# A change to a kernel

A Trainium2 kernel in raw Bass. Each change is traced through the code before it is run; then its result is given, and at the end why.

## The inputs

From the reference program:

~~~python
D_MODEL = 1024
BATCH = 1
SEQ = 256
DEPTH = 2
N_MIXERS = 2
N_SSM_LAYERS = (DEPTH + 1) // 2
N_ATTN_LAYERS = DEPTH // 2
SSM_WIDTH = D_MODEL
SSM_GROUP = 16
SSM_GROUPS = SSM_WIDTH // SSM_GROUP
SSM_STATE = 64
DT_MIN = 1e-3
DT_MAX = 1e-1
HEAD_DIM = 128
N_HEADS = D_MODEL // HEAD_DIM
ATTN_WIDTH = N_HEADS * HEAD_DIM
ROT_DIM = HEAD_DIM // 4
ROPE_THETA = 500000.0
MOBA_BLOCK = 256
MOBA_TOPK = 3
Q_CHUNK = 128
NORM_EPS = 1e-6
MLA_HEADS = 8
MLA_NOPE = 64
MLA_ROPE = 32
MLA_V = 64
MLA_Q_RANK = 256
MLA_KV_RANK = 128
Q_BLOCK = 128
CONV_CH = 512
CONV_WIDTH = 31
RET_HEADS = 4
RET_DK = 128
RET_DV = 256
RET_CHUNK = 128
FFN_HIDDEN = -(-8 * D_MODEL // (3 * 256)) * 256
N_BRANCH = 3
ROPE_BASE = 10000.0
EPS = 1e-6
IN_SPLITS = (MLA_Q_RANK, MLA_KV_RANK, MLA_ROPE, 2 * CONV_CH,
             RET_HEADS * RET_DK, RET_HEADS * RET_DK, RET_HEADS * RET_DV, RET_HEADS * RET_DV,
             N_BRANCH * D_MODEL)
_drawn_inputs = setup_inputs
def setup_inputs(seed=0):
    out = dict(first_inputs(seed))
    for name, value in second_inputs(seed + 1).items():
        if name != "x":
            out[name + "_2"] = value
    return out
def setup_inputs(seed=0):
    import zlib
    import numpy as np
    out = dict(_drawn_inputs(seed))
    spreads = {}
    factors = {'norm_g': 3.538,
     'ssm_a_re': 43.493,
     'ssm_b_glu': 8.0,
     'attn_q_gain': 8.0,
     'attn_k_gain': 8.0,
     'ln_ffn_post_2': 16.783,
     'mla_q_norm_2': 21.819,
     'mla_kv_norm_2': 8.0,
     'conv_ln_g_2': 22.512,
     'conv_ln_b_2': 23.856,
     'ret_gn_g_2': 27.552,
     'ln_mix_post_2': 8.0,
     'ln_ffn_pre_2': 3.658,
     'conv_b_dw_2': 8.0,
     'ret_decay_logits_2': 29.72}
    for name, (base, spread) in spreads.items():
        noise = np.random.default_rng([zlib.crc32(name.encode()), seed]).standard_normal(out[name].shape)
        drawn = base * np.exp(spread * noise) if base else spread * noise
        out[name] = __import__('jax').numpy.asarray(drawn.astype(out[name].dtype))
    for name, factor in factors.items():
        out[name] = (out[name] * factor).astype(out[name].dtype)
    return out
~~~

## The kernel

This version passes the check below. Parts that the changes do not touch are left out, as marked.

~~~python
import math
from contextlib import ExitStack
import numpy as np
import concourse.bass as bass
from concourse import mybir
F32 = mybir.dt.float32
F32R = mybir.dt.float32r
I32 = mybir.dt.int32
ALU = mybir.AluOpType
ACT = mybir.ActivationFunctionType
AX = mybir.AxisListType.X
P = 128
SEQ = 256
TT = SEQ // P
D = 1024
DT = D // P
# ... lines 17 to 21 left out
PARTS = 4
PQ = Q // PARTS
PCOLS = D // PARTS
JB = P // NSUB
GB = GROUPS // PARTS // JB
# ... lines 27 to 37 left out
FCH = 256
FFN_F = HT // 2 - 1
R, R0 = 6, 4
AHEAD = R - 2
SLOT = 1024
WHOLE = 16
# ... lines 44 to 46 left out
def weight_plan():
# ... lines 48 to 52 left out
    add("ssm_in.", 4, 512, DT)
    add("glu.", 2, 512, DT)
    add("ssm_out.", 2, 512, DT)
    for i in ATTN_ORDER:
        chunks.append((f"attn_in.{i}", 512, [(k, 2) for k in range(0, DT, 2)]))
    add("attn_out.", 2, 512, DT)
    for l in range(DEPTH2):
        add(f"L{l}.lat.", 1, QR + KVR + ROPE, DT)
        add(f"L{l}.glu.", 2, 512, DT)
        add(f"L{l}.uq.", 2, 384, QR // P)
        add(f"L{l}.ukv.", 2, 512, KVR // P)
        add(f"L{l}.ret.", 6, 512, DT)
        add(f"L{l}.gate.", 6, 512, DT)
        add(f"L{l}.mla_o.", 2, 512, 4)
        add(f"L{l}.ret_o.", 2, 512, DT)
        add(f"L{l}.conv_o.", 2, 512, 4)
        add(f"L{l}.out.", 2, 512, DT)
        add(f"L{l}.ffn.", HID // FCH, 2 * FCH, DT)
# ... lines 71 to 93 left out
NORMS = ["hn", "h1"] + [f"L{l}.{n}" for l in range(DEPTH2) for n in ("h", "h2")]
# ... lines 95 to 121 left out
def build(nc, stream, consts, x_in, ssm_ab, ssm_ldt, ssm_bc, rows, qk_gain, positions, decay, conv_p, lat_gain, out):
# ... lines 123 to 125 left out
    slots[a:a + DT] = [slots[n] for n in (a, a + 1, b, b + 1, a + 2, b + 2, a + 3, b + 3)]
    a, b = table["attn_out.0"]["first"], table["attn_out.1"]["first"]
    slots[a:a + DT] = [slots[n + k] for k in range(DT // 2) for n in (a, b)]
    for name, c in table.items():
        at = [n for n, x in enumerate(slots) if x["chunk"] == name]
        c["start"], c["end"] = at[0], at[-1] + 1
        c["par"] = 0 if WHOLE // 2 <= c["first"] < WHOLE else c["index"] % 2
    tiled = ["glu.0", "glu.1", "ssm_out.1", "attn_out.0", "attn_out.1"] + [f"L{l}.{n}.1" for l in range(DEPTH2) for n in ("conv_o", "out", "down")]
    tiled = {name: n + 1 for n, name in enumerate(tiled)}
    u_scr = nc.dram_tensor("u_scratch", [PARTS * JB, SEQ, GB * GROUP], F32, kind="Internal").ap()
    y_scr = nc.dram_tensor("y_scratch", [PARTS * JB, SEQ, GB * GROUP], F32, kind="Internal").ap()
    ctx = ExitStack()
    with ctx:
# ... lines 139 to 148 left out
        with ExitStack() as s0:
            c_alt = sb("c_mats_alt", [P, 4, PQ, SUB * GROUP], F32, s0)
            f0 = sb("hn_F", [P, DT, SEQ], F32, s0)
        w_hi = sb("weights_hi", [P, R, SLOT], F32R)
        place = [n % R0 if n < WHOLE else (n - WHOLE) % R for n in range(NS)]
        loads = [place[:n + 1].count(place[n]) for n in range(NS)]
        before = [max((m for m in range(n) if place[m] == place[n]), default=None) for n in range(NS)]
        def low(n, cols):
            return w_lo[:, place[n], cols]
# ... lines 158 to 171 left out
        with ExitStack() as s0:
            toep = sb("toeplitz", [P, 2, SUB, PCOLS], F32, s0)
        f_hi = sb("act_F_hi", [P, DT, SEQ], F32R)
        f_lo = sb("act_F_lo", [P, DT, SEQ], F32R)
        with ExitStack() as s1:
            uT = sb("u_T", [P, TT, D], F32, s1)
            zT = sb("z_T", [P, TT, D], F32, s1)
# ... lines 179 to 189 left out
            col_rows = sb("column_rows", [2 * DT, P], F32, s1)
            cols_F = sb("columns", [P, 2 * DT], F32, s1)
            d_pat = sb("d_pattern", [P, DT, GROUP], F32, s1)
# ... lines 193 to 204 left out
            gelu_w = sb("scan_more", [P, TT, PCOLS], F32, s1)
# ... lines 206 to 208 left out
            yT = hT
# ... lines 210 to 266 left out
        x_in4 = [sem(f"x_in{k}") for k in range(DT // 2)]
# ... lines 268 to 275 left out
        y_hi_made, y_lo_made = sem("y_hi_made"), sem("y_lo_made")
        y_landed = [sem(f"y_landed{k}") for k in range(PARTS)]
# ... lines 278 to 396 left out
        dve_steps = sem("dve_steps")
# ... lines 398 to 405 left out
        def stats_of(name, n):
            if name not in stat_cols:
                stat_cols[name] = (sum(k for _, k in stat_cols.values()), n)
            a = stat_cols[name][0]
            return stat[:, a:a + n]
# ... lines 411 to 464 left out
        halves = [slice(h * (D // 2), (h + 1) * (D // 2)) for h in range(2)]
# ... lines 466 to 472 left out
        def _(pe):
# ... lines 474 to 488 left out
            def wait_turned(n):
                if n > DT // 2:
                    pe.wait_ge(turned_lo, n - DT // 2)
# ... lines 492 to 505 left out
            def hidden_slot(s, par, hi, lo, first, last):
# ... lines 507 to 511 left out
                for kk in range(s["nk"]):
                    k = s["k"] + kk
                    for m in range(w // P):
                        cols = slice(kk * w + m * P, kk * w + (m + 1) * P)
                        wh, wl = w_hi[:, place[pos], cols], low(pos, cols)
# ... lines 517 to 521 left out
            def tile_slot(at, t):
# ... lines 523 to 527 left out
                if t == 0:
                    pe.wait_ge(lo_made, at + 1 - WHOLE)
# ... lines 530 to 532 left out
                for kk in range(s["nk"]):
                    k = k0 + s["k"] + kk
                    wh = w_hi[:, place[at], kk * w:(kk + 1) * w]
                    wl = low(at, slice(kk * w, (kk + 1) * w))
# ... lines 537 to 542 left out
            def run(n):
                nonlocal pos
                for _ in range(n):
# ... lines 546 to 549 left out
                    if pos < WHOLE:
                        i = whole_slot(s, par, first, last)
                    elif ".ffn." in s["chunk"] or s["chunk"] in ("attn_in.6", "attn_in.7"):
                        pe.wait_ge(lo_made, pos + 1 - WHOLE)
# ... lines 554 to 561 left out
            def by_tile(n, before):
                nonlocal pos
                a = pos
                for t in range(TT):
                    for j in range(n):
                        pos = a + j if t else a
                        for step in before.get((t, j), ()):
                            step()
                        name = slots[a + j]["chunk"]
                        i = tile_slot(a + j, t)
                        if t == TT - 1:
                            i.then_inc(slot_used, 1)
                        elif name in tiled and a + j == table[name]["end"] - 1:
                            i.then_inc(first_tile, 1)
                for j in range(n):
                    name = slots[a + j]["chunk"]
                    acc_user[table[name]["par"]] = name
                pos = a + n
# ... lines 580 to 627 left out
            pe.transpose(mixed_bank[0][:, 0:2 * DT], col_rows[:, :], const[0:2 * DT, C_ID:C_ID + 2 * DT]).then_inc(cols_turned, 1)
            mix_user[0] = (cols_copied, 1)
            def turned_x(k):
                turn("hn", k + 2, tiles_of(xT), lambda t, k: (x_in4[k // 2], 16), begin=k)
            turned_x(0)
            for n in range(DT // 2):
# ... lines 634 to 636 left out
                if n + 1 < DT // 2:
# ... lines 638 to 703 left out
            def states_part(qd):
# ... lines 705 to 707 left out
                for n in range(4):
                    for q in (0, 2, 4, 6, 1, 3, 5, 7):
                        for e in range(2):
                            o = turned_bank[e][32 * (q // 2):32 * (q // 2) + 32, (q % 2) * P:(q % 2 + 1) * P]
                            rowsel = slice(64 * e, 64 * e + 64)
                            i = pe.matmul(o, st[rowsel, qd % 2, n // 2, q, :], cm[rowsel, n, q, :], start=False,
                                          stop=(n == 3), skip_group_check=True)
                            if q == PQ - 1 and n == 3:
                                i.then_inc(y_ready, 1)
            def turned_y(part):
                for t in range(TT):
                    pe.wait_ge(y_landed[part], 16 * TT)
                b = mix(f"y{part}", y_lo_made, part + 1)
                for t in range(TT):
                    for kk in range(2):
                        i = pe.transpose(b[:, kk * SEQ + t * P:kk * SEQ + (t + 1) * P],
                                         yT[:, t, (2 * part + kk) * P:(2 * part + kk + 1) * P], ident)
                i.then_inc(mixed, 1)
            def glu_slot(part):
                pe.wait_ge(y_lo_made, part + 1)
                run(1)
            run(2)
            taps(0)
            run(1)
            turned_taps_and_b(0)
            run(1)
            turned_u(0)
            run(1)
            state_terms(0)
            taps(1)
            run(1)
            turned_taps_and_b(1)
            own_steps(0)
            states_part(0)
            turned_u(1)
            run(1)
            state_terms(1)
            taps(2)
            run(1)
            turned_taps_and_b(2)
            own_steps(1)
            states_part(1)
            turned_u(2)
            run(1)
            state_terms(2)
            taps(3)
            run(1)
            turned_taps_and_b(3)
            own_steps(2)
            turned_u(3)
            state_terms(3)
            states_part(2)
            run(2)
            own_steps(3)
            turned_y(0)
            turned_y(1)
            states_part(3)
            glu_slot(0)
            glu_slot(1)
            turned_y(2)
            glu_slot(0)
            glu_slot(1)
            glu_slot(2)
            turned_y(3)
            glu_slot(2)
            def turner(name, src, ready):
                return (lambda t, half: lambda: turn_tile(name, t, half, src, ready),
                        lambda t, half: lambda: tile_ready(name, t, half))
            def norm_turner(name, no):
# ... lines 777 to 784 stand in the diff
                        (1, 0): [have(1, 0)], (1, 2): [have(1, 1)]})
            run(ATTN_AHEAD - 4)
            def heads(tag, n_heads, dk, src_q, src_k, qk, probs, probs_t, base, masked, roped, gap, product):
                for i in range(n_heads + 1):
                    h, done = i - 1, base + i
                    if i < n_heads:
                        pe.wait_ge(*roped(i))
                        b = mix(f"{tag}.qk{i}", qk_copied, done + 1)
                        for n, src in enumerate((src_q, src_k)):
                            for t in range(TT):
                                x = pe.transpose(b[0:dk, (2 * n + t) * P:(2 * n + t + 1) * P], src(t, i), ident)
                        x.then_inc(mixed, 1)
                    gap()
                    if i > 0:
                        pe.wait_ge(probs_scaled, 2 * done)
                        b = mix(f"{tag}.pt{h}", probs_T_copied, done)
                        for qt in range(TT):
                            for kt in range(TT):
                                n = 2 * kt + qt
                                x = pe.transpose(b[:, n * P:(n + 1) * P], probs[:, h % 2, qt, kt * P:(kt + 1) * P], ident)
                        x.then_inc(mixed, 1)
                    if i < n_heads:
                        pe.wait_ge(qk_copied, done + 1)
                        b = mix(f"{tag}.s{i}", *((scores_masked, done + 1) if masked else (probs_made, 2 * done + 2)))
                        for qt in range(TT):
                            x = pe.matmul(b[:, qt * SEQ:(qt + 1) * SEQ], qk[0:dk, i % 2, qt * P:(qt + 1) * P],
                                          qk[0:dk, i % 2, SEQ:2 * SEQ], start=True, stop=True)
                        x.then_inc(mixed, 1)
                    gap()
                    if i > 0:
                        pe.wait_ge(probs_T_copied, done)
                        product(h, lambda kt: probs_t[:, h % 2, kt, :, :].rearrange("p q k -> p (q k)"))
            def attn_gap():
                if slots[pos]["chunk"].startswith("attn_out."):
                    pe.wait_ge(attn_lo, slots[pos]["k"] // 2 + 1)
                run(1)
            def attn_product(h, probs):
                pe.wait_ge(v_copied, 2 * (h // 4) + 2)
                b = mix(f"attn.o{h}", *((outs_copied, h + 1) if h < HEADS - 2 else (attn_rows, h - HEADS // 2 + 2)))
                for kt in range(TT):
                    x = pe.matmul(b[:, 0:SEQ], vT[:, kt, h * HD:(h + 1) * HD], probs(kt), start=(kt == 0), stop=(kt == TT - 1))
                x.then_inc(mixed, 1)
            heads("attn", HEADS, HD, lambda t, h: qT[:, t, h * HD:(h + 1) * HD], lambda t, h: kT[:, t, h * HD:(h + 1) * HD],
                  a_qk, a_p, a_pt, 0, True, lambda h: (attn_qk_roped, 4 * (h // 4) + 4), attn_gap, attn_product)
            go, have = norm_turner("L0.h", 2)
            by_tile(4, {(0, 0): [lambda: pe.wait_ge(attn_lo, HEADS // 2 - 1)], (0, 2): [lambda: pe.wait_ge(attn_lo, HEADS // 2 + 1)],
                        (1, 3): [go(0, 0), go(0, 1)]})
            for l in range(DEPTH2):
                by_tile(4, {(0, 0): [go(0, 0), go(0, 1), have(0, 0)] if l else [have(0, 0)], (0, 2): [have(0, 1)],
                            (0, 3): [go(1, 0), go(1, 1)], (1, 0): [have(1, 0)], (1, 2): [have(1, 1)]})
                run(7)
                turn(f"L{l}.lat", 3, tiles_of(cnT), lambda t, k: (lat_rows, 2 * l + t + 1))
                run(1)
                split_made()
                run(12)
                pe.wait_ge(conv_glu_rows, TT * (l + 1))
                for n in range(2):
                    b = mix(f"L{l}.cin{n}", conv_in, 2 * l + n + 1)
                    for kk in range(2):
                        for t in range(TT):
                            k = 2 * n + kk
                            x = pe.transpose(b[:, kk * SEQ + t * P:kk * SEQ + (t + 1) * P], conv_a[:, t, k * P:(k + 1) * P], ident)
                    x.then_inc(mixed, 1)
                pe.wait_ge(mla_roped, 2 * TT * (l + 1))
# ... lines 849 to 852 left out
                def mla_product(h, probs):
# ... lines 854 to 859 left out
                    both = slice(h - h % 2, h - h % 2 + 2)
# ... lines 861 to 930 left out
                go, have = turner(f"L{l}.merged", lambda t, k: gates[:, 0, t, k * P:(k + 1) * P],
                                  lambda t, half: (merged, 4 * l + 2 * half + t + 1))
                by_tile(2, {(0, 1): [go(0, 0)], (1, 0): [go(1, 0)], (1, 1): [go(0, 1)]})
                by_tile(4, {(0, 0): [have(0, 0)], (0, 2): [have(0, 1), go(1, 1)], (1, 0): [have(1, 0)], (1, 2): [have(1, 1)]})
                by_tile(4, {})
                go, have = norm_turner(f"L{l}.h2", 3 + 2 * l)
                by_tile(4, {(0, 0): [go(0, 0), go(0, 1), have(0, 0)], (0, 2): [have(0, 1)],
                            (0, 3): [go(1, 0), go(1, 1)], (1, 0): [have(1, 0)], (1, 2): [have(1, 1)]})
# ... lines 939 to 951 left out
                by_tile(4, {})
                if l + 1 < DEPTH2:
                    go, have = norm_turner(f"L{l + 1}.h", 4 + 2 * l)
            assert pos == NS, (pos, NS)
        @block.sync
        def _(sp):
# ... lines 958 to 971 left out
            def y_to_rows(qd):
# ... lines 973 to 975 left out
                cols = slice(qd * PCOLS, (qd + 1) * PCOLS)
                for t in range(TT):
                    sp.dma_start(yT[:, t, cols].rearrange("p (j d) -> p j d", j=JB),
                                 y_scr[JB * qd:JB * (qd + 1), t * P:(t + 1) * P, :].rearrange("j p d -> p j d")).then_inc(y_landed[qd], 16)
# ... lines 980 to 982 left out
            for s, d in enumerate(slots):
                n = d["nk"] * d["width"]
                if s < DT // 2:
                    cols = slice(s * 2 * P, (s + 1) * 2 * P)
                    sp.dma_start(xT[:, :, cols], x_in[:, :, cols]).then_inc(x_in4[s], 16)
# ... lines 988 to 991 left out
                if s == DT // 2 + 2:
# ... lines 993 to 997 left out
                else:
                    if s >= WHOLE:
                        sp.wait_ge(c_mats_made, PARTS)
                        sp.wait_ge(c_paired, 2 * PARTS)
# ... lines 1002 to 1009 left out
        def _(act):
            pos = 0
            def make_hi(s):
                n = slots[s]["nk"] * slots[s]["width"]
                if s < WHOLE:
                    return
                act.wait_ge(raw_in[place[s]], 16 * loads[s])
                if s < WHOLE + R:
                    act.wait_ge(slot_used, WHOLE)
# ... lines 1019 to 1048 left out
            def norm_square(name, t, half, ready, value):
                act.wait_ge(ready, value)
                norms_squared()
                a = stats_of(name, 8)
                squares(xT[:, t, halves[half]], a[:, 2 * t + half:2 * t + half + 1], norm_sums, norms_squared.n, D ** -0.5)
            def tile_hi(name, t, half, scale=1.0, ahead=AHEAD):
                n, p = turn_at[f"{name}.{t}.{half}"]
                splits(p + ahead)
                act.wait_ge(turned, n + 1)
                act.activation(f_hi[:, 4 * half:4 * half + 4, t * P:(t + 1) * P],
                               turned_bank[n % 2][:, :].rearrange("p (k t) -> p k t", t=P),
                               ACT.Copy, scale=scale).then_inc(turned_hi, 1)
            def evac(name, tiles=range(TT)):
                l, kind, i = split_name(name)
                cols = slice(i * 512, (i + 1) * 512)
                odd = slice((i % 2) * 512, (i % 2 + 1) * 512)
# ... lines 1065 to 1067 left out
                for t in tiles:
                    b = bank_of(act, name, t)
                    read, value = who[t][0], who[t][1]
                    if kind == "ssm_in." and i < 2:
                        act.wait_ge(norm_roots, 1)
                        act.activation(uT[:, t, cols], b, ACT.Copy, scale=stats_of("hn", 6)[:, 2 + t:3 + t]).then_inc(read, 1)
                        act.wait_ge(read, value)
                        act.dma_start(u_scr[2 * JB * i:2 * JB * (i + 1), t * P:(t + 1) * P, :].rearrange("j p d -> p j d"),
                                      uT[:, t, cols].rearrange("p (j d) -> p j d", d=GB * GROUP)).then_inc(u_stored[i], 16)
                    elif kind == "ssm_in.":
                        act.wait_ge(norm_roots, TT)
                        act.activation(zT[:, t, odd], b, ACT.Tanh, scale=stats_of("hn", 6)[:, 4 + t:5 + t]).then_inc(z_tanh, 1)
# ... lines 1080 to 1088 left out
                    elif kind == "lat.":
                        a = stats_of(f"L{l}.lat", 8)
# ... lines 1091 to 1110 left out
                    elif kind in ("out.", "down."):
                        a = stats_of(f"L{l}.{kind}post", 8)
# ... lines 1113 to 1131 left out
            def gained(k):
                n = turn_at[f"hn.{k // 2}"][0]
# ... lines 1134 to 1155 left out
            for k in range(DT // 2):
                act.wait_ge(x_in4[k], 16)
            a = stats_of("hn", 6)
# ... lines 1159 to 1162 left out
            def pair_c(qd):
                if qd > 0:
                    act.wait_ge(mixed, mix_at[f"ssm{qd - 1}.taps"][0] + 1)
                for e in range(2):
                    rowsel = slice(64 * e, 64 * e + 64)
# ... lines 1168 to 1199 left out
                act.activation(u_by_group[:, :, :, :], u_sub[:, qd % 2, :, :].rearrange("p m (g c) -> p g m c", c=GROUP), ACT.Copy).then_inc(u_ordered, 1)
            def group_u(qd):
                b = mixed_of(f"ssm{qd}.u")
                if qd > 1:
                    act.wait_ge(y_ready, 2 * qd - 2)
                act.activation(u_group_F[:, qd % 2, :, :], b[:, :].rearrange("p (g k) -> p g k", k=P), ACT.Copy).then_inc(u_groups_copied, 1)
            def gelu_square(qd):
                if qd > 0:
                    act.wait_ge(gelu_made, qd)
                for e in range(2):
                    act.wait_ge(y_ready, 2 * qd + e + 1)
                    x = act.activation(gel[:, e, :], turned_bank[e][:, 0:2 * P], ACT.Square, scale=math.sqrt(0.044715))
                x.then_inc(y_squared, 1)
            def gelu_tanh(qd):
                act.wait_ge(gelu_in, qd + 1)
                act.activation(gel[:, :, :], gel[:, :, :], ACT.Tanh, scale=math.sqrt(2.0 / math.pi)).then_inc(gelu_tanh_made, 1)
            def y_hi(part):
                b = mixed_of(f"y{part}")
                act.activation(f_hi[:, 2 * part:2 * part + 2, :], b.rearrange("p (k t) -> p k t", t=SEQ), ACT.Copy,
                               scale=0.5).then_inc(y_hi_made, 1)
            taps(0)
            order_u(0)
            turned_taps_and_b(0)
            group_u(0)
            run(4)
            order_u(1)
            pair_c(1)
            taps(1)
            turned_taps_and_b(1)
            pair_c(2)
            group_u(1)
            gelu_square(0)
            order_u(2)
            taps(2)
            gelu_tanh(0)
            turned_taps_and_b(2)
            evac("ssm_in.2")
            pair_c(3)
            group_u(2)
            gelu_square(1)
            order_u(3)
            gelu_tanh(1)
            taps(3)
            turned_taps_and_b(3)
            group_u(3)
            gelu_square(2)
            gelu_tanh(2)
            pos = WHOLE
            act.wait_ge(y_ready, 2 * (PARTS - 1))
            evac("ssm_in.3")
            splits(WHOLE + 1)
            y_hi(0)
            splits(WHOLE + 2)
            y_hi(1)
            gelu_square(3)
            gelu_tanh(3)
            splits(WHOLE + 3)
            y_hi(2)
            splits(WHOLE + 6)
            y_hi(3)
            splits(WHOLE + DT + 2)
            def glu_tanh_of(i, t):
                act.wait_ge(glu_biased, 2 * t + i + 1)
# ... lines 1263 to 1272 stand in the diff
            run(4)
            act.wait_ge(angles, 2)
            n = RDK + ROPE
            flat = scan_w[:, :, :, :].rearrange("p a q k -> p (a q k)")
            act.activation(flat[:, 2 * n:4 * n], flat[:, 2 * n:4 * n], ACT.Sin).then_inc(sines, 1)
            def normed_tail(name, x_at):
                nonlocal pos
                end = pos + 4
                if name == "h1":
                    for t in range(TT):
                        norm_square(name, t, 0, x_updated, x_at + t + 1)
                    splits(end)
                    norm_square(name, 0, 1, x_updated, x_at + 3)
                else:
                    splits(end)
                    for half in range(2):
                        norm_square(name, 0, half, x_updated, x_at + half + 1)
                splits(end + 2)
                for half in range(2):
                    tile_hi(name, 0, half, ahead=3)
                splits(end + 3)
                if name != "h1":
                    norm_square(name, 1, 0, x_updated, x_at + 3)
                norm_square(name, 1, 1, x_updated, x_at + 4)
                for half in range(2):
                    tile_hi(name, 1, half, ahead=4)
                pos = end
            def post_normed_tail(name, l, kind, no):
                nonlocal pos
                end = pos + table[f"L{l}.{kind}1"]["n"]
                splits(end + 1)
                evac(f"L{l}.{kind}1", [0])
                splits(end + 2)
                x_at = 8 * l + (kind == "down.") * 4
                for half in range(2):
                    norm_square(name, 0, half, x_normed, x_at + half + 1)
                evac(f"L{l}.{kind}1", [1])
                for half in range(2):
                    tile_hi(name, 0, half, ahead=2)
                splits(end + 3)
                for half in range(2):
                    norm_square(name, 1, half, x_normed, x_at + half + 3)
                for half in range(2):
                    tile_hi(name, 1, half, ahead=4)
                pos = end
            normed_tail("h1", 0)
            run(ATTN_AHEAD)
            def heads(tag, n_heads, dk, qk, probs, probs_t, stt, base, masked, gap, extra, out):
                for i in range(n_heads + 1):
                    if i < n_heads:
                        b = take(f"{tag}.qk{i}")
                        act.activation(qk[0:dk, i % 2, :], b[0:dk, :], ACT.Copy).then_inc(qk_copied, 1)
                    if i > 0:
                        h = i - 1
                        act.wait_ge(sums_inverted, base + h + 1)
                        for t in range(TT):
                            act.activation(probs[:, h % 2, t, :], probs[:, h % 2, t, :], ACT.Copy,
                                           scale=stt[:, h % 2, 4 + t:5 + t]).then_inc(probs_scaled, 1)
                    gap(i, 0)
                    if i > 0:
                        b = take(f"{tag}.pt{i - 1}")
                        act.activation(probs_t[:, (i - 1) % 2, :, :, :].rearrange("p a b c -> p (a b c)"), b[:, :],
                                       ACT.Copy).then_inc(probs_T_copied, 1)
                    if i < n_heads:
                        b = take(f"{tag}.s{i}")
                        act.wait_ge(max_found, base + i + 1)
                        for t in range(TT):
                            src, col, scale = ((a_s[:, i % 2, t, :], t, 1.0) if masked else
                                               (b[:, t * SEQ:(t + 1) * SEQ], 6 + t, MQK ** -0.5))
                            act.activation(probs[:, i % 2, t, :], src, ACT.Exp, bias=stt[:, i % 2, col:col + 1], scale=scale,
                                           accum_out=stt[:, i % 2, 2 + t:3 + t]).then_inc(probs_made, 1)
# ... lines 1344 to 1369 left out
            for l in range(DEPTH2):
# ... lines 1371 to 1396 left out
                def mla_out(h):
                    if h % 2:
# ... lines 1399 to 1401 left out
                        for e in range(2):
                            rows = slice(MV * e, MV * (e + 1))
# ... lines 1404 to 1410 left out
                r = stats_of(f"L{l}.ret", 32)
# ... lines 1412 to 1437 left out
                turn_hi(f"L{l}.ro", f_hi, DT, 0.5, begin=4)
# ... lines 1439 to 1441 left out
                for t, half in ((0, 0), (1, 0), (0, 1), (1, 1)):
                    tile_hi(f"L{l}.merged", t, half, 0.5)
# ... lines 1444 to 1462 left out
        def _(dve):
            count = Count()
            pos = 0
            def make_lo(s):
                n = slots[s]["nk"] * slots[s]["width"]
                if s < WHOLE:
                    return
                dve.wait_ge(hi_made, s + 1 - WHOLE)
                dve.tensor_tensor(low(s, slice(0, n)), raw[:, place[s], 0:n], w_hi[:, place[s], 0:n].bitcast(F32),
# ... lines 1472 to 1494 left out
            def stt(o, a, s, b, op0=ALU.mult, op1=ALU.mult):
                return dve.scalar_tensor_tensor(out=o, in0=a, scalar=s, in1=b, op0=op0, op1=op1)
# ... lines 1497 to 1509 left out
            def apply_norm(no, gain, t):
                g = gain_row(dve, gain)
                a = stats_of(NORMS[no], 8)
                dve.wait_ge(norm_roots, 2 * no + t + 1)
                for e in halves:
                    stt(hT[:, t, e], xT[:, t, e], a[:, 6 + t:7 + t], g[:, e]).then_inc(rows_normed, 1)
            def tile_lo(name, t, half, scale=1.0, ahead=AHEAD):
                n, p = turn_at[f"{name}.{t}.{half}"]
                splits(p + ahead)
                dve.wait_ge(turned_hi, highs(n))
                part = (slice(None), slice(4 * half, 4 * half + 4), slice(t * P, (t + 1) * P))
                stt(f_lo[part], turned_bank[n % 2][:, :].rearrange("p (k t) -> p k t", t=P), scale,
                    f_hi[part].bitcast(F32), ALU.mult, ALU.subtract).then_inc(turned_lo, 1)
            def evac(name, tiles=range(TT)):
                l, kind, i = split_name(name)
                cols = slice(i * 512, (i + 1) * 512)
                odd = slice((i % 2) * 512, (i % 2 + 1) * 512)
# ... lines 1527 to 1545 left out
                for t in tiles:
                    b = bank_of(dve, name, t)
                    read = who[t][0]
                    if kind == "ssm_in.":
                        dve.wait_ge(z_tanh, 2 * (i - 2) + t + 1)
                        stt(zT[:, t, odd], zT[:, t, odd], 1.0, b, ALU.add).then_inc(read, 1)
                    elif kind in ("ssm_out.", "attn_out."):
                        tt(xT[:, t, cols], b, xT[:, t, cols], ALU.add).then_inc(read, 1)
                    elif kind == "attn_in.":
                        dve.wait_ge(attn_z_tanh, 2 * (i - 6) + t + 1)
                        stt(z_heads(i, t), z_heads(i, t), 1.0, b, ALU.add).then_inc(read, 1)
                    elif kind == "glu.":
                        dve.wait_ge(conv_tanh_made, 2 * l + t + 1)
                        stt(conv_a[:, t, :], conv_t[:, t, :], 1.0, conv_a[:, t, :], ALU.add).then_inc(conv_glu_rows, 1)
                    elif kind == "ret." and i < 2:
                        ret_rope(l, i, t, b, read)
                    elif kind == "ret.":
                        dve.wait_ge(ret_g_tanh, 4 * l + 2 * (i - 4) + t + 1)
                        stt(ret_g[:, t, odd], ret_g[:, t, odd], 1.0, b, ALU.add).then_inc(read, 1)
                    elif kind == "mla_o.":
                        stt(gates[:, 0, t, cols], gates[:, 0, t, cols], 1.0, b, ALU.add).then_inc(read, 1)
                    elif kind in ("conv_o.", "ret_o."):
                        n = 1 if kind == "conv_o." else 2
                        stt(gates[:, n, t, cols], gates[:, n, t, cols], 1.0, b, ALU.add).then_inc(read, 1)
                        dve.wait_ge(read, who[t][1])
                        x = tt(gates[:, 0, t, cols], gates[:, 0, t, cols], gates[:, n, t, cols], ALU.add)
# ... lines 1572 to 1575 left out
                    elif kind in ("out.", "down."):
                        dve.wait_ge(post_sums, 8 * l + (kind == "down.") * 4 + 2 * i + t + 1)
                        g = gain_row(dve, f"L{l}.mix_post" if kind == "out." else f"L{l}.ffn_post")
                        tt(hT[:, t, cols], b, g[:, cols], ALU.mult).then_inc(read, 1)
                    elif kind == "ffn." and i == 0:
                        part = slice(t * FCH, (t + 1) * FCH)
                        dve.wait_ge(ffn0_tanh, TT * l + t + 1)
                        stt(ffn_t[:, 0, part], ffn_t[:, 0, part], 1.0, b[:, 0:FCH], ALU.add).then_inc(dve_steps, count())
                        dve.wait_ge(dve_steps, count.n)
                        tt(ffn_h[:, 0, part], ffn_t[:, 0, part], b[:, FCH:2 * FCH], ALU.mult).then_inc(read, 1)
                    elif kind == "ffn." and t == 0:
                        dve.wait_ge(ffn_tanh, FFN_F * l + i)
                        stt(ffn_t[:, i % 2, :], ffn_t[:, i % 2, :], 1.0, b, ALU.add).then_inc(read, 1)
# ... lines 1589 to 1596 left out
            def reduced(ang, turns_w, cos_w, sin_w):
                for w, quarter in ((sin_w, 0.0), (cos_w, 0.25)):
# ... lines 1599 to 1602 left out
                    stt(w, turns_w, -PI_A, ang, ALU.mult, ALU.add).then_inc(dve_steps, count())
                    dve.wait_ge(dve_steps, count.n)
                    stt(w, turns_w, -PI_B, w, ALU.mult, ALU.add).then_inc(dve_steps, count())
                    dve.wait_ge(dve_steps, count.n)
                    stt(w, turns_w, -PI_C, w, ALU.mult, ALU.add).then_inc(dve_steps, count())
# ... lines 1608 to 1636 left out
            dve.tensor_copy(cols_F[:, :], mixed_bank[0][:, 0:2 * DT]).then_inc(cols_copied, 1)
# ... lines 1638 to 1647 left out
            tt(d_pat[:, :, :], one_of[:, :].unsqueeze(1).broadcast_to([P, DT, GROUP]),
               cols_F[:, DT:2 * DT].unsqueeze(2).broadcast_to([P, DT, GROUP]), ALU.mult).then_inc(d_pattern_made, 1)
# ... lines 1650 to 1771 left out
                tt(g0, s3_, ec, ALU.mult).then_inc(dve_steps, count())
                tt(g1, s1_, es, ALU.mult).then_inc(dve_steps, count())
                dve.wait_ge(dve_steps, count.n)
                if qd > 1:
                    dve.wait_ge(y_ready, 2 * qd - 2)
                n = NSUB - 1
                tt(st[:, qd % 2, 0, :, 1:], s0[:, :, 0:n], s2__[:, :, 0:n], ALU.subtract).then_inc(dve_steps, count())
                tt(st[:, qd % 2, 1, :, 1:], g0[:, :, 0:n], g1[:, :, 0:n], ALU.add).then_inc(states_made, 1)
            def gelu_sum(qd):
                dve.wait_ge(y_squared, qd + 1)
                for e in range(2):
                    x = stt(gel[:, e, :], gel[:, e, :], 1.0, turned_bank[e][:, 0:2 * P], ALU.add)
                    if e == 0:
                        x.then_inc(dve_steps, count())
                    else:
                        x.then_inc(gelu_in, 1)
            def gelu_product(qd):
                dve.wait_ge(gelu_tanh_made, qd + 1)
                if qd > 0:
                    dve.wait_ge(y_stored, 16 * qd)
                for g in range(GB):
                    half = slice((g // 2) * P, (g // 2 + 1) * P)
                    x = stt(y_sub[:, :, g * GROUP:(g + 1) * GROUP], gel[:, g % 2, half].rearrange("p (l c) -> p l c", c=GROUP), 1.0,
                            turned_bank[g % 2][:, half].rearrange("p (l c) -> p l c", c=GROUP), ALU.add)
                    if g < GB - 1:
                        x.then_inc(dve_steps, count())
                    else:
                        x.then_inc(gelu_made, 1)
            def y_lo(part):
                b = mixed_bank[mix_at[f"y{part}"][0] % 2]
                dve.wait_ge(y_hi_made, part + 1)
                two = slice(2 * part, 2 * part + 2)
                stt(f_lo[:, two, :].rearrange("p k t -> p (k t)"), b[:, :], 0.5,
                    f_hi[:, two, :].rearrange("p k t -> p (k t)").bitcast(F32), ALU.mult, ALU.subtract).then_inc(y_lo_made, 1)
            b_mats(0)
            c_mats(0)
            c_mats(1)
            b_mats(1)
            turns_from(NSUB // 4, (ev[:, 0, :], ev[:, 1, :]), 1)
            turns_from(NSUB // 2, (par[:, 16, :], par[:, 17, :]), 2)
            scan_states(0)
            b_mats(2)
            gelu_sum(0)
            c_mats(2)
            gelu_product(0)
            scan_states(1)
            evac("ssm_in.2")
            b_mats(3)
            gelu_sum(1)
            c_mats(3)
            gelu_product(1)
            scan_states(2)
            scan_states(3)
            gelu_sum(2)
            gelu_product(2)
            evac("ssm_in.3")
            pos = WHOLE
            dve.wait_ge(slot_used, WHOLE)
            dve.wait_ge(c_paired, 2 * PARTS)
            splits(WHOLE + 1)
            y_lo(0)
            splits(WHOLE + 2)
            y_lo(1)
# ... lines 1835 to 1849 stand in the diff
            def glu_gate(i, t):
                dve.wait_ge(glu_tanh, 2 * t + i + 1)
                stt(yT[:, t, halves[i]], glu_part(i, t), 1.0, yT[:, t, halves[i]], ALU.add).then_inc(glu_rows, 1)
            glu_bias(0, 0)
            glu_bias(1, 0)
# ... lines 1855 to 1864 stand in the diff
            pos += DT
            rope_angles()
            run(4)
            rope_tables()
            def normed_tail(name, last, gain):
                nonlocal pos
                no, end = NORMS.index(name), pos + 4
                splits(end)
                for chunk in last:
                    evac(chunk, [0])
                splits(end + 1)
                apply_norm(no, gain, 0)
                for half in range(2):
                    tile_lo(name, 0, half, ahead=3)
                for chunk in last:
                    evac(chunk, [1])
                splits(end + 3)
                apply_norm(no, gain, 1)
                for half in range(2):
                    tile_lo(name, 1, half, ahead=4)
                pos = end
            def residual(l, kind, t):
                a = stats_of(f"L{l}.{kind}post", 8)
                dve.wait_ge(mix_scaled if kind == "out." else ffn_scaled, 4 * l + 3 + t)
                dve.wait_ge(post_roots, 4 * l + (kind == "down.") * 2 + t + 1)
                for e in halves:
                    stt(xT[:, t, e], hT[:, t, e], a[:, 6 + t:7 + t], xT[:, t, e], ALU.mult, ALU.add).then_inc(x_normed, 1)
            def post_normed_tail(name, l, kind, gain):
                nonlocal pos
                last = f"L{l}.{kind}1"
                end = pos + table[last]["n"]
                splits(end + 1)
                evac(last, [0])
                residual(l, kind, 0)
                splits(end + 2)
                if name:
                    no = NORMS.index(name)
                    dve.wait_ge(x_normed, 8 * l + (kind == "down.") * 4 + 2)
                    apply_norm(no, gain, 0)
                evac(last, [1])
                if name:
                    for half in range(2):
                        tile_lo(name, 0, half, ahead=2)
                residual(l, kind, 1)
                if name:
                    splits(end + 3)
                    dve.wait_ge(x_normed, 8 * l + (kind == "down.") * 4 + 4)
                    apply_norm(no, gain, 1)
                    for half in range(2):
                        tile_lo(name, 1, half, ahead=4)
                pos = end
            def qk_sums(i):
                a, e = stats_of(f"qk{i}", 16), QK_NO[i]
                for t in range(TT):
                    dve.wait_ge(squares_made, 2 * e + t + 1)
                    dve.tensor_reduce(a[:, 4 * t:4 * t + 4], sq[:, t, :].rearrange("p (h d) -> p h d", d=HD), AX, ALU.add).then_inc(squares_summed, 1)
            def qk_rows(i):
                part = slice((i % 2) * 512, (i % 2 + 1) * 512)
                return [(qT, kT)[i // 2][:, t, part].rearrange("p (h d) -> p h d", d=HD) for t in range(TT)]
            def qk_norm(i):
                a = stats_of(f"qk{i}", 16)
                dve.wait_ge(qk_roots, QK_NO[i] + 1)
                dve.wait_ge(qk_gain_in, 48)
                v = qk_rows(i)
                for t in range(TT):
                    for h in range(4):
                        n = 8 + 4 * t + h
                        stt(v[t][:, h, :], v[t][:, h, :], a[:, n:n + 1], qkg[:, i // 2, :]).then_inc(dve_steps, count())
# ... lines 1933 to 1950 left out
            def heads(tag, n_heads, stt_, base, masked, gap, extra, out):
                for i in range(n_heads + 1):
                    gap(i, 0)
                    if i < n_heads:
# ... lines 1955 to 1957 left out
                        if masked:
                            src = a_s[:, i % 2, :, :]
                            mask = const[:, C_MASK:C_MASK + TT * SEQ].rearrange("p (t k) -> p t k", t=TT)
                            stt(src, sc, HD ** -0.5, mask, ALU.mult, ALU.add).then_inc(scores_masked, 1)
# ... lines 1962 to 1977 left out
            def attn_lo_of(a, n, made):
                dve.wait_ge(attn_hi, made)
                flat = [x[:, a:a + n, :].rearrange("p h q -> p (h q)") for x in (f_lo, gF, f_hi)]
                stt(flat[0], flat[1], 0.5, flat[2].bitcast(F32), ALU.mult, ALU.subtract).then_inc(attn_lo, 1)
            def gate_pair(k):
                dve.wait_ge(outs_copied, 2 * k + 2)
                dve.wait_ge(attn_z_silu, k + 1)
                part = gF[:, 2 * k:2 * k + 2, :].rearrange("p h q -> p (h q)")
                tt(part, part, szF[:, 2 * k:2 * k + 2, :].rearrange("p h q -> p (h q)"), ALU.mult).then_inc(attn_rows, 1)
# ... lines 1987 to 2009 left out
            def log_decays():
# ... lines 2011 to 2026 left out
                for k in range(19, 1, -2):
                    stt(p_, p_, 1.0 / k, s2_, ALU.add, ALU.mult).then_inc(dve_steps, count())
                    dve.wait_ge(dve_steps, count.n)
                stt(p_, p_, 1.0, s_, ALU.add, ALU.mult).then_inc(dve_steps, count())
                ts(e_, lgw[:, 5, :], 0.0, None, ALU.min).then_inc(dve_steps, count())
                dve.wait_ge(dve_steps, count.n)
                stt(lg[:, :], p_, -2.0, e_, ALU.mult, ALU.add).then_inc(dve_steps, count())
            def latent(l):
                a = stats_of(f"L{l}.lat", 8)
                dve.wait_ge(lat_roots, l + 1)
                dve.wait_ge(layer_params_in, 48 * (l + 1))
                for t in range(TT):
                    stt(cnT[:, t, 0:QR], cT[:, t, 0:QR], a[:, 4 + t:5 + t], latp[:, 0:QR]).then_inc(dve_steps, count())
                    stt(cnT[:, t, QR:QR + KVR], cT[:, t, QR:QR + KVR], a[:, 6 + t:7 + t], latp[:, QR:QR + KVR]).then_inc(lat_rows, 1)
# ... lines 2041 to 2086 left out
            for l in range(DEPTH2):
# ... lines 2088 to 2094 left out
                def decay_arguments():
# ... lines 2096 to 2099 left out
                    for h in range(RH):
                        c = 8 * l + h + RH
                        stt(r_d[:, h, 0, 0:P], const[:, C_DB:C_DB + P], lg[:, c:c + 1], r_d[:, h, 0, 0:P], ALU.mult,
                            ALU.add).then_inc(decay_args, 1)
                def taps(a, b):
                    dve.wait_ge(conv_in, 2 * (l + 1))
                    for n in range(a, b):
                        for k in range(4):
# ... lines 2108 to 2110 left out
                            else:
                                dve.wait_ge(dve_steps, count.n - 3)
                                i = stt(conv_sum[:, k, :], x, cfp[:, k, n:n + 1], conv_sum[:, k, :], ALU.mult, ALU.add)
# ... lines 2114 to 2129 left out
                def mla_out(h):
                    if h % 2:
# ... lines 2132 to 2134 left out
                        for e in range(2):
                            rows = slice(MV * e, MV * (e + 1))
# ... lines 2137 to 2143 left out
                a = stats_of(f"L{l}.conv", 6)
# ... lines 2145 to 2155 left out
                r = stats_of(f"L{l}.ret", 32)
# ... lines 2157 to 2165 left out
                for h in range(RH):
                    dve.wait_ge(decays_made, RH * l + h + 1)
                    b = take(f"L{l}.rs{h}")
                    stt(r_s[:, h % 2, :, :].rearrange("p t k -> p (t k)"), b[:, :], RDK ** -0.5,
# ... lines 2170 to 2176 left out
                for h2 in range(2):
                    e = slice(h2 * 2 * RDV, (h2 + 1) * 2 * RDV)
# ... lines 2179 to 2184 left out
                turn_lo(f"L{l}.ro", f_hi, f_lo, DT, 0.5, begin=4)
                dve.wait_ge(conv_out_tanh, l + 1)
                flat = conv_sum[:, :, :].rearrange("p k t -> p (k t)")
                stt(flat, junk[:, :], 1.0, flat, ALU.add).then_inc(conv_silu, 1)
                dve.wait_ge(conv_hi, l + 1)
                stt(cf_lo[:, :, :].rearrange("p k t -> p (k t)"), flat, 0.5,
                    cf_hi[:, :, :].rearrange("p k t -> p (k t)").bitcast(F32), ALU.mult, ALU.subtract).then_inc(conv_split, 1)
                run(10)
                tile_lo(f"L{l}.merged", 0, 0, 0.5)
                evac(f"L{l}.conv_o.1", [0])
                tile_lo(f"L{l}.merged", 1, 0, 0.5)
                tile_lo(f"L{l}.merged", 0, 1, 0.5)
                evac(f"L{l}.conv_o.1", [1])
                tile_lo(f"L{l}.merged", 1, 1, 0.5)
# ... lines 2199 to 2201 left out
                for c in range(HT // 2 + 1):
                    if c < HT // 2:
                        run(4)
                    if c > 0:
                        dve.wait_ge(hid_hi, HT // 2 * l + c)
                        hid = ffn_h[:, (c - 1) % 2, :] if c > 1 else mixed_bank[mix_at[f"L{l}.f0"][0] % 2][:, :]
                        stt(h2_lo[:, 2 * c - 2:2 * c, :].rearrange("p k t -> p (k t)"), hid, 0.5,
# ... lines 2209 to 2213 left out
        def _(pool):
# ... lines 2215 to 2231 left out
            def root_of_norm(no, t, sums):
                pool.wait_ge(norm_sums, TT + 4 * (no - 1) + sums)
                root_of_sums(stats_of(NORMS[no], 8), t, norm_roots)
            for n in range(2):
                pool.dma_start(col_rows[n * DT:(n + 1) * DT, :], rows[n, :].rearrange("(k p) -> k p", p=P)).then_inc(col_rows_in, 16)
# ... lines 2237 to 2270 left out
gel[:, 0, :], gel[:, 1, :]))
# ... lines 2272 to 2277 left out
                if n == 2:
                    a = stats_of("hn", 6)
# ... lines 2280 to 2287 left out
            a = stats_of("hn", 6)
# ... lines 2289 to 2299 left out
            for i, n in QK_NO.items():
                pool.wait_ge(squares_summed, 2 * n + 2)
                a = stats_of(f"qk{i}", 16)
                roots(a[:, 8:16], a[:, 0:8], HD, qk_roots)
            load_gain(5)
            for l in range(DEPTH2):
# ... lines 2306 to 2312 left out
                a = stats_of(f"L{l}.lat", 8)
# ... lines 2314 to 2321 left out
                a = stats_of(f"L{l}.conv", 6)
                pool.wait_ge(conv_stats, 2 * (l + 1))
                roots(a[:, 4:6], a[:, 0:4].rearrange("p (t m) -> p m t", m=2)[:, 1], 1.0, conv_roots)
                r = stats_of(f"L{l}.ret", 32)
# ... lines 2326 to 2336 left out
                for kind in ("out.", "down."):
                    a = stats_of(f"L{l}.{kind}post", 8)
# ... lines 2339 to 2350 left out
def lay_out(inputs):
    a = {k: np.asarray(v) for k, v in inputs.items()}
    table, slots, total = weight_plan()
    def weights(name):
# ... lines 2355 to 2357 left out
        c = slice(512 * i, 512 * (i + 1))
# ... lines 2359 to 2374 left out
        if base == "ffn.":
            f = slice(FCH * i, FCH * (i + 1))
# ... lines 2377 to 2424 left out
~~~

## The check

Each version is built for the chip and then run in the instruction-level simulator with its race detector on. The run must end, and the outputs must be finite and agree with the reference within bounds. A version can fail by a data race, a semaphore race, a deadlock, NaN or inf, wrong values, a read of memory that it has not written, or a refusal by the build. The simulator fills memory that was never written with NaN and refuses most reads of bytes that still belong to an earlier tile. The race detector takes semaphore waits and drains, with what follows from them, as order. Queue order serves between TensorE's matmuls and transposes, except in the row-tile case below; on another engine it does not order a compute instruction's write after an earlier compute instruction's read, whatever the distance. It also counts as data races, when nothing orders them, two engines on one PSUM bank and 32-partition quadrant, reads included; two matmuls from different row tiles of one tiling mode into one bank and quadrant; and two Pool instructions in which different Q7 cores both read or both write the same 16 partitions, the cores being counted from each operand's start partition. A wait on an engine's compute instruction covers its earlier compute instructions. Most reads of SBUF or PSUM bytes last written under another tensor's name are refused, padding included.

## Change 1, to the kernel above

~~~diff
--- before.py
+++ after.py
@@ -777,8 +777,8 @@
                 return turner(name, tiles_of(hT), lambda t, half: (rows_normed, normed(no, t, half)))
             go, have = turner("yg", tiles_of(yT), lambda t, half: (glu_rows, 2 * t + half + 1))
             by_tile(2, {(0, 0): [lambda: pe.wait_ge(y_lo_made, PARTS)], (1, 1): [go(0, 0)]})
-            by_tile(4, {(0, 0): [go(0, 1), have(0, 0)], (0, 1): [go(1, 0)], (0, 2): [have(0, 1)], (0, 3): [go(1, 1)],
-                        (1, 0): [have(1, 0)], (1, 2): [have(1, 1)]})
+            by_tile(4, {(0, 0): [go(0, 1), have(0, 0)], (0, 1): [go(1, 0)], (0, 2): [have(0, 1)],
+                        (1, 0): [have(1, 0), go(1, 1)], (1, 2): [have(1, 1)]})
             go, have = norm_turner("h1", 1)
             by_tile(4, {(1, 3): [go(0, 0), go(0, 1)]})
             by_tile(4, {(0, 0): [have(0, 0)], (0, 2): [have(0, 1)], (0, 3): [go(1, 0), go(1, 1)],
@@ -1263,10 +1263,11 @@
                 act.activation(glu_part(i, t), glu_part(i, t), ACT.Tanh, scale=0.5).then_inc(glu_tanh, 1)
             glu_tanh_of(0, 0)
             glu_tanh_of(1, 0)
+            tile_hi("yg", 0, 0, 0.125, 3)
             glu_tanh_of(0, 1)
-            tile_hi("yg", 0, 0, 0.125, 3)
+            tile_hi("yg", 0, 1, 0.125, 2)
+            splits(WHOLE + DT + 3)
             glu_tanh_of(1, 1)
-            tile_hi("yg", 0, 1, 0.125, 2)
             tile_hi("yg", 1, 0, 0.125, 3)
             tile_hi("yg", 1, 1, 0.125, 4)
             pos += DT
@@ -1835,15 +1836,21 @@
             gelu_sum(3)
             gelu_product(3)
             splits(WHOLE + 3)
+            def y_gated(part):
+                dve.wait_ge(y_landed[part], 16 * TT)
+                dve.wait_ge(y_hi_made, part + 1)
+                a = stats_of("hn", 6)
+                cols = slice(part * PCOLS, (part + 1) * PCOLS)
+                for t in range(TT):
+                    stt(yT[:, t, cols], zT[:, t, cols], a[:, 2 + t:3 + t], yT[:, t, cols]).then_inc(dve_steps, count())
+            y_gated(0)
             y_lo(2)
+            y_gated(1)
             splits(WHOLE + 6)
+            y_gated(2)
             y_lo(3)
-            splits(WHOLE + DT)
-            for k in range(PARTS):
-                dve.wait_ge(y_landed[k], 16 * TT)
-            a = stats_of("hn", 6)
-            for t in range(TT):
-                stt(yT[:, t, :], zT[:, t, :], a[:, 2 + t:3 + t], yT[:, t, :]).then_inc(dve_steps, count())
+            y_gated(3)
+            splits(WHOLE + DT + 1)
             dve.wait_ge(dve_steps, count.n)
             def glu_bias(i, t):
                 tt(glu_part(i, t), bank_of(dve, f"glu.{i}", t), gain_row(dve, "b_glu")[:, halves[i]], ALU.add).then_inc(glu_biased, 1)
@@ -1855,10 +1862,12 @@
             glu_gate(0, 0)
             glu_gate(1, 0)
             glu_bias(0, 1)
-            tile_lo("yg", 0, 0, 0.125, 3)
+            tile_lo("yg", 0, 0, 0.125, 2)
             glu_gate(0, 1)
+            splits(WHOLE + DT + 2)
+            tile_lo("yg", 0, 1, 0.125, 2)
+            splits(WHOLE + DT + 3)
             glu_bias(1, 1)
-            tile_lo("yg", 0, 1, 0.125, 2)
             glu_gate(1, 1)
             tile_lo("yg", 1, 0, 0.125, 3)
             tile_lo("yg", 1, 1, 0.125, 4)
~~~

### Trace

1. The diff, hunk by hunk.
 - PE: `go(1, 1)` of "yg" moves from slot (0,3) to (1,0) of the first `by_tile(4)`, behind `have(1, 0)`. It touches `turned_bank`, `turned`, `glu_rows`.
 - ACT: `tile_hi` (0,0) moves ahead of `glu_tanh_of(0, 1)`, and (0,1) ahead of `glu_tanh_of(1, 1)`, with `splits(WHOLE + DT + 3)` added.
 - DVE: the whole-row multiply of `yT` becomes four `y_gated(part)` calls among the `y_lo` calls. `splits(24)` becomes `splits(25)`.
 - DVE: `tile_lo` (0,0) takes ahead 2, (0,1) moves ahead of `glu_bias(1, 1)`, and `splits(26)` and `splits(27)` are added.

2. Slot numbers. `ssm_in` fills 0..15 and glu fills 16..23. Six `glu_slot` calls take 16..21, `by_tile(2)` takes 22 and 23, and `ssm_out.0` takes 24..27. From 16 on, the place is (n-16)%6, so 24, 25, 26, 27 reuse the places of 18, 19, 20, 21.

3. Does the moved `go(1, 1)` change a recorded position? In `by_tile`, `pos = a + j if t else a`. At (0,3) this is 24, and at (1,0) it is 24+0 = 24. `tile_hi` and `tile_lo` with ahead 4 therefore still reach `splits(28)`. The turn order (0,0), (0,1), (1,0), (1,1) is also kept, so bank parity and counts stay.

4. Could PE block at slot 27, tile 0, which now precedes `go(1, 1)`? `tile_slot` waits `lo_made` 12. On DVE, slot 27 is made only by `splits(28)` inside `tile_lo("yg", 1, 1, ...)`. There `splits(p + ahead)` stands before `dve.wait_ge(turned_hi, highs(n))`, and ACT's `tile_hi` likewise splits before `act.wait_ge(turned, n + 1)`. Both need only `go(1, 0)` from PE, issued at (0,1). Place 5 was freed by slot 21. Slot 27 arrives without the (1,1) turn, so there is no cycle.

5. The remaining weights. Slot 24, tile 0 waits `lo_made` 9, given by `splits(25)`. Slot 25 waits 10, given by `splits(26)` after `glu_gate(0, 1)`, itself the producer of `glu_rows` 3 for `go(1, 0)`. Slot 26 waits 11, given by DVE `splits(27)`. That needs `hi_made` 11 from ACT's new `splits(27)`, placed before `glu_tanh_of(1, 1)`. ACT reaches it after `tile_hi` (0,1), which needs `go(0, 1)` with `glu_rows` 2. Slot 26 reuses slot 20's place, finished before `turned_y(3)`. Every demand is met by earlier work.

6. Order of the ACT/DVE handshakes.
 - `glu_biased` rises in the order (0,0), (1,0), (0,1), (1,1), and `glu_tanh_of` consumes it in that order.
 - ACT `tile_hi` (0,0) needs PE's `go(0, 0)` at (1,1) of `by_tile(2)`, which needs `glu_rows` 1 from `glu_gate(0, 0)`. That needs only the first tanh, already issued.
 - DVE's `glu_bias(0, 1)` precedes `tile_lo` (0,0) and needs slot 22, tile 1, issued by PE before `go(0, 0)`.
 - `glu_gate(0, 1)` needs tanh 3, issued after `tile_hi` (0,0).
 - DVE `tile_lo` (0,1) needs `tile_hi` (0,1), which precedes tanh 4 and does not need `glu_bias(1, 1)`.
 The queues therefore agree with each other, with no crossed wait.

7. Is `f_hi` overwritten while a glu matmul still reads it? Tile (0,0) replaces k 0..3 of token tile 0, read by slots 16..19, all before `go(0, 0)` on PE. Tile (0,1) replaces k 4..7 of token tile 0, last read by slots 22 and 23 at t = 0, before `go(0, 1)`. Tile (1,0) writes token tile 1 after slot 23, t = 1. Each `tile_hi` waits the `turned` count of its own transpose, and a wait on that instruction covers earlier PE ones; the skill page on the tensor engine says matmuls complete in program order. `f_lo` follows through `turned_hi`. Moving ACT earlier loses nothing.

8. Turned banks: `go(1, 0)` reuses the bank of (0,0) and `go(1, 1)` that of (0,1), each behind `wait_turned` on the matching `turned_lo`. DVE is the later reader in each pair, since `tile_lo` waits `turned_hi`, so release by `turned_lo` covers both. `have(1, 0)` before `go(1, 1)` asks for `tile_lo` (1,0), which needs `glu_gate(1, 1)`. That gate needs slot 23, t = 1, already past. Closed.

9. `y_gated(part)` overwrites `yT[:, t, part*256:(part+1)*256]`. Does PE still read it? `turned_y(part)` reads columns `(2 * part + kk) * P`, the same 256. Its `mixed` increment is what `y_hi` waits through `mixed_of`, and `y_gated` waits `y_hi_made` part + 1. For part 0 that is 1, for part 3 it is 4. The DMA writes are covered by `y_landed[part]` at 32, both tiles. Landings for other parts are in disjoint columns.

10. Does the early read of `zT` follow its DVE writer? `evac("ssm_in.3")` writes `zT`, and the first `y_gated` no longer follows `y_lo(3)`. Between them stand `gelu_sum(3)`, which increments `gelu_in`, ACT's `gelu_tanh(3)`, which waits `gelu_in` 4, and `gelu_product(3)`, which waits `gelu_tanh_made` 4. That round trip completes earlier DVE instructions, `zT` writes included. The `hn` scale columns were already known through `norm_roots` to ACT and `z_tanh` to DVE. The order holds at part 0, the tightest point.

11. Do the gates read finished products? The eight new instructions each use `then_inc(dve_steps, count())`, and `dve.wait_ge(dve_steps, count.n)` still stands after `splits(25)` and before `glu_bias`. All columns are covered, so any overlay of `glu_part` is also guarded. Operands are SBUF fp32 of shape [128, 256] with a [128,1] scalar, as VectorE takes them.

12. Can `y_gated` stall the chain to `y_lo`? Parts 0 and 1 were already transposed for `y_lo(0)` and `y_lo(1)`. `y_gated(2)` follows `y_lo(2)`, and `y_gated(3)` follows `y_lo(3)`. `splits(25)` then needs `hi_made` 9, from ACT `splits(26)`, which needs slots 18 and 19 used. Those need `lo_made` up to 4 and `y_lo_made` up to 2, both given earlier by DVE. No ring forms.

13. Accumulators: `ssm_out.0` shares parity with glu.0. The exact wait lines in `tile_slot` are left out, but the `glu_biased` order is unchanged. The removed outer `a` has no printed later use without its own assignment.

14. Forecast: no fault follows from the printed lines. The riskiest new access is `y_gated(0)`, reading `zT` and overwriting `yT` early. It is closed by `dve.wait_ge(gelu_tanh_made, qd + 1)` for `zT` and `dve.wait_ge(y_hi_made, part + 1)` for `yT`. The slot 27 wait is closed by the split standing before the turn wait.

Verdict before the run: it passes the check (chance of passing: 88 in 100).

### Result

The version passed the check. It also gave the right result on a Trainium2 chip.

## Why change 1 passed

A near version deadlocked:

~~~text
DeadlockException: Deadlock detected!
simulate(): machine quiescent with 41 timeline(s) still parked — deadlock:
  core 0 I-1038: parked on SemWait { wait: SyncWait { sync_type: semaphore, id: 129, ant_name: Some("weights_lo_made"), wait_mode: sem_ge_imm, wait_value: Some(11), wait_reg: None }, receive_overhead_ns: 29 }
  core 0 I-11069: parked on SemWait { wait: SyncWait { sync_type: semaphore, id: 128, ant_name: Some("weights_hi_made"), wait_mode: sem_ge_imm, wait_value: Some(11), wait_reg: None }, receive_overhead_ns: 7 }
[cut]
~~~

From that version to this one:

~~~diff
--- before.py
+++ after.py
@@ -1267,4 +1267,5 @@
             glu_tanh_of(0, 1)
             tile_hi("yg", 0, 1, 0.125, 2)
+            splits(WHOLE + DT + 3)
             glu_tanh_of(1, 1)
             tile_hi("yg", 1, 0, 0.125, 3)
~~~

The place most easily broken is weight slot 26. DVE now calls `splits(WHOLE + DT + 3)`, which is 27, before `glu_bias(1, 1)`. Its `make_lo(26)` waits `hi_made` 26 + 1 - 16 = 11.

ACT has reached only 10 by then: `tile_hi("yg", 0, 1, 0.125, 2)` splits to 24 + 2 = 26. Its next command, `glu_tanh_of(1, 1)`, waits `glu_biased` 4, which comes from the `glu_bias(1, 1)` that DVE has not reached. The added ACT `splits(WHOLE + DT + 3)` makes slot 26's high part before that wait and breaks the ring.

The near version lacks exactly this line and deadlocks. I-11069, parked on `weights_hi_made` 11, is likely DVE in `make_lo(26)`. I-1038, parked on `weights_lo_made` 11, is likely PE at slot 26, tile 0, a victim of the ring. ACT's own wait is in the cut part.

In the kernel before the change, DVE had no split to 27 ahead of `glu_bias(1, 1)`, so ACT needed none there. The deciding rule comes from the code: each queue runs in order, and the increment DVE waits for must not stand behind an ACT wait on later DVE work.

The trace in hindsight. Step 5 decided it: it asks who supplies `lo_made` 11, and finds "ACT's new `splits(27)`, placed before `glu_tanh_of(1, 1)`". The recount agrees: `hi_made` 11, slot 26 in place (26 - 16) % 6 = 4, as slot 20. Step 6 supplies the other half of the order, `glu_biased` 4. The trace did not spell out the ring that arises without that line, and step 14 gave more weight to `y_gated(0)`. Step 8 rests on the left-out `turn_tile`, step 9 on `mixed_of`, and step 13 on `tile_slot` and the index lines. The passing run settles those doubts for the checker, and the chip run gave the right result.

To carry over. When a weight split is moved ahead of a producer on one engine, check that the partner engine makes the matching half before its own wait on that producer, counting the semaphore values on both queues.
